# A change to a kernel

A Trainium2 kernel in raw Bass. Each change is traced through the code before it is run; then its result is given, and at the end why.

## The inputs

From the reference program:

~~~python
D_MODEL = 1024
BATCH = 1
SEQ = 256
DEPTH = 1
MIX_WIDTH = D_MODEL
POOL_WIDTH = MIX_WIDTH // 2
POOL_WINDOWS = (2, 4, 8, 16)
N_POOL_GROUPS = len(POOL_WINDOWS)
POOL_GROUP_DIM = POOL_WIDTH // N_POOL_GROUPS
ATTN_WIDTH = MIX_WIDTH - POOL_WIDTH
HEAD_DIM = 64
N_ATTN_HEADS = ATTN_WIDTH // HEAD_DIM
DILATED_BRANCHES = ((128, 1), (512, 4), (2048, 16))
ATTN_BLOCK = 128
IN_WIDTH = POOL_WIDTH + 3 * ATTN_WIDTH
N_REL_BUCKETS = 32
REL_MAX_EXACT = N_REL_BUCKETS // 2
REL_MAX_DISTANCE = 2048
N_EXPERTS = 32
TOP_K = 4
D_EXPERT = D_MODEL
SWIGLU_LIMIT = 7.0
SWIGLU_ALPHA = 1.702
MOE_BLOCK = 128
PLE_DIM = 256
NORM_EPS = 1e-6
NEG_INF = -1e30
DEPTH_2 = 2
N_A_LAYERS = DEPTH_2 // 2
N_B_LAYERS = DEPTH_2 - N_A_LAYERS
LRU_WIDTH = D_MODEL
LRU_HEADS = 8
LRU_BLOCK = LRU_WIDTH // LRU_HEADS
CONV_WIDTH = 4
LRU_C = 8.0
ATTN_HEADS = 16
ATTN_HEAD_DIM = 64
ATTN_WIDTH_2 = ATTN_HEADS * ATTN_HEAD_DIM
Q_BLOCK = 128
PEER_HEADS = 8
PEER_NKEYS = 128
PEER_TOPK = 16
PEER_QDIM = 256
def setup_inputs(seed=0):
    out = dict(first_inputs(seed))
    for name, value in second_inputs(seed + 1).items():
        if name != "x":
            out[name + "_2"] = value
    return out
def setup_inputs(seed=0):
    import zlib
    import numpy as np
    out = dict(_drawn_inputs(seed))
    spreads = {}
    factors = {'b_gate_up': 8.0,
     'b_down': 8.0,
     'g_ple': 6.614,
     'norm_mix_2': 5.139,
     'a_b_r_2': 8.0,
     'a_b_i_2': 8.0,
     'kv_norm_2': 14.609,
     'norm_ffn_2': 35.966,
     'norm_ple_2': 64.0,
     'final_norm_2': 8.045}
    for name, (base, spread) in spreads.items():
        noise = np.random.default_rng([zlib.crc32(name.encode()), seed]).standard_normal(out[name].shape)
        drawn = base * np.exp(spread * noise) if base else spread * noise
        out[name] = __import__('jax').numpy.asarray(drawn.astype(out[name].dtype))
    for name, factor in factors.items():
        out[name] = (out[name] * factor).astype(out[name].dtype)
    return out
~~~

## The kernel

This version passes the check below. Parts that the changes do not touch are left out, as marked.

~~~python
from contextlib import ExitStack
import numpy as np
import concourse.bass as bass
import concourse.mybir as mybir
F32 = mybir.dt.float32
F32R = mybir.dt.float32r
BF16 = mybir.dt.bfloat16
I32 = mybir.dt.int32
U32 = mybir.dt.uint32
ACT = mybir.ActivationFunctionType
ALU = mybir.AluOpType
AX_X = mybir.AxisListType.X
P = 128
T = 256
D = 1024
DT = D // P
TT = T // P
W = DT * T
# ... lines 19 to 38 left out
ROWS = 10
ROW = 2 * D
# ... lines 41 to 48 left out
BIG = 16 * ROW
# ... lines 50 to 56 left out
ASK, ASK_COPY, SCORE, SCORE_KEEP = (45, 49), (49, 53), (49, 53), (50, 54)
TOKENS, CHOOSE = 54, 51
TAIL_TICKS = 9
# ... lines 60 to 66 stand in the diff
C_INV = 6 * P
C_COLS = C_INV + 4 * PAD
PARAMS = {}
# ... lines 70 to 87 left out
    hot = (bucket(np.maximum(dist, 0))[None, :] == np.arange(32)[:, None]).astype(np.float32)
    return base, np.ascontiguousarray(np.broadcast_to(mask, (P, SPAN))), hot
def plan():
# ... lines 91 to 97 stand in the diff
            ("ask0_", 8), ("keys0_", 1), ("ask1_", 8), ("keys1_", 1))),
    ):
        first[name] = n
        n += chunks
# ... lines 102 to 108 stand in the diff
    return now
def by_tanh(f, t):
    return 1 <= f <= TT and t // SHARES in TANH_UNITS
class Tally:
    def __init__(self, eng, sem):
        self.eng, self.sem, self.n, self.turns = eng, sem, 0, 0
    def mark(self, ins):
        ins.then_inc(self.sem, 1)
        self.n += 1
        return self.n
    def wait(self, n=None):
        self.eng.wait_ge(self.sem, self.turns + (self.n if n is None else n))
    def link(self, ins):
        self.mark(ins)
        self.wait()
    def enter(self, turn, per, begin=0):
# ... lines 125 to 128 left out
def program(nc, io, out):
    first = plan()
    with ExitStack() as ctx:
        def sb(name, shape, dt=F32):
            return ctx.enter_context(nc.sbuf_tensor(name, shape, dt))
        def sem(name):
            return ctx.enter_context(nc.semaphore(name))
        big = sb("big", [P, BIG])
        ring = sb("ring", [P, RING, SLOT])
        xT = sb("xT", [P, W])
        hT = sb("hT", [P, W])
        mT = sb("mT", [P, W])
# ... lines 141 to 146 left out
        ps = ctx.enter_context(nc.psum_tensor("ps", [P, 8, BANK], F32))
# ... lines 148 to 155 left out
        def tile(buf, c, n=T):
            return buf[:, c * n:(c + 1) * n]
        def half(bank, e):
            return ps[:, bank + e // 2, (e % 2) * T:(e % 2 + 1) * T]
        w_loaded = [sem(f"w_loaded{k}") for k in range(RING)]
        w_used = sem("w_used")
        x_loaded = [sem(f"x_loaded{k}") for k in range(4)]
        con_loaded, par_loaded = sem("con_loaded"), sem("par_loaded")
        attn_loaded, bias_loaded = sem("attn_loaded"), sem("bias_loaded")
        x_ready, h_ready = sem("x_ready"), sem("h_ready")
        sq_ready, ss_done, rms_ready = sem("sq_ready"), sem("ss_done"), sem("rms_ready")
        eps_ready, p_loaded = sem("eps_ready"), sem("p_loaded")
        dve_step, act_step = sem("dve_step"), sem("act_step")
        names = (
# ... lines 170 to 174 left out
            "gate_ready conv_ready yg_ready lam_in lam_exp ri_ready lru_exp lru_e lru_sqrt gated_ready "
            "pq_ready scores_kept tok_ready idx_ready cv_ready cv_exp dots_ready gelu_ready coef_ready "
            "diags_ready rows_used x_turned x_kept xk_ready rms_kept hs_ready h_turned hd_act hd_dve gate_kept "
            "k_copied k_turned k2_ready v2_ready q_copied q_turned q2_ready "
            "z_done ln_ready spm_ready rc_done arg_ready w_exp a_ready o_done o_ready tile_done scored sq_tile ss_tile rt_tile gates_done sums_in sq_summed root_turned col_ready early_used late_used "
            "out_ready out_stored moe_step gu_used dn_used"
        ).split()
        S = {n: sem(n) for n in names}
# ... lines 183 to 188 stand in the diff
        TAIL = MOE_CHUNKS * MOE_COLS
        tail = big[:, TAIL:BIG]
        q1, k1, v1 = (tail[:, k * 1024:(k + 1) * 1024] for k in range(3))
# ... lines 192 to 199 left out
        prob = [hT[:, k * SPAN:(k + 1) * SPAN] for k in range(2)]
        probT = [hT[:, (2 + k) * SPAN:(3 + k) * SPAN] for k in range(2)]
# ... lines 202 to 215 left out
        m_x = tail[:, 0:MW]
        m_h2 = tail[:, 1024:1024 + MW]
        m_gu = tail[:, 2048:3072]
# ... lines 219 to 225 stand in the diff
        sq_sums = small[:, 2048:2048 + T]
        w_ri = big[:, (ROWS - 1) * ROW:ROWS * ROW]
        CHAIN = ROWS * ROW
        at = lambda a, n: big[:, CHAIN + a:CHAIN + a + n]
        k2, v2, q2 = at(0, 2 * D), at(2 * D, 2 * D), at(4 * D, D)
        scr, gatebuf = at(5 * D, D), at(6 * D, D)
        a_buf, sp_buf, w_buf, spm_buf = at(7 * D, D), at(8 * D, D), at(9 * D, D), at(10 * D, 4 * P)
        pq2 = at(7 * D, 2 * D)
        early = [at(k * D, D) for k in (0, 1, 2, 3, 4, 7, 8, 9, 10, 11)]
        late = early
# ... lines 236 to 244 stand in the diff
        def narrow(bank, c):
# ... lines 246 to 254 stand in the diff
            return buf.rearrange("p (c t) -> p c t", c=DT)[:, 4 * b:4 * b + 4, tt * P:(tt + 1) * P]
        sv, si, sif = small[:, 0:32], small[:, 32:64].bitcast(U32), small[:, 64:96]
        cand, cand2, p_tmp = small[:, 96:352], small[:, 352:608], small[:, 608:736]
# ... lines 258 to 265 left out
        def rows(n):
            return big[:, n % ROWS * ROW:(n % ROWS + 1) * ROW]
# ... lines 268 to 289 left out
        def _(sync):
# ... lines 291 to 293 left out
            def load(n, src, cols=SLOT, rows=P):
                free(n)
                sync.dma_start(ring[0:rows, n % RING, 0:cols], src).then_inc(w_loaded[n % RING], 16)
            def dense(seg, w, halves=1):
                for h in range(halves):
                    for c in range(DT):
                        load(first[seg] + h * DT + c, w[c * P:(c + 1) * P, h * SLOT:(h + 1) * SLOT])
# ... lines 301 to 303 left out
            def gate_up(e, n=None):
                for k in range(0, GU_CHUNKS, 2):
                    if n is not None:
                        sync.wait_ge(S["gu_used"], n * GU_CHUNKS + (k + 2 - GU_CHUNKS))
                    sync.dma_start(moe_pair(k), io["w_gate_up"][e, k // 2, :, :]).then_inc(moe_loaded[k // 2], 16)
# ... lines 309 to 314 left out
            def last_down(n):
                for k in range(0, DN_CHUNKS, 2):
                    sync.wait_ge(S["gu_used"], n * GU_CHUNKS + (k + 2))
                    sync.dma_start(moe_pair(k), io["w_down"][EXPERTS - 1, k // 2, :, :]).then_inc(moe_loaded[k // 2], 16)
# ... lines 319 to 329 left out
            def x_part(k):
                sync.dma_start(tile(xT, k, 512), io["x"][:, k * 512:(k + 1) * 512]).then_inc(x_loaded[k], 16)
# ... lines 332 to 335 left out
            sync.dma_start(par[:, :], io["params"]).then_inc(par_loaded, 16)
# ... lines 337 to 341 left out
            sync.dma_start(con[:, :], io["consts"]).then_inc(con_loaded, 16)
            w_in(2)
            sync.dma_start(cmask, io["reach"]).then_inc(attn_loaded, 16)
            sync.dma_start(hot, io["hot"]).then_inc(attn_loaded, 16)
            sync.dma_start(relb, io["rel_bias"]).then_inc(attn_loaded, 16)
            for n in range(3, DT):
                w_in(n)
            sync.dma_start(moe_bias, io["b_gate_up"]).then_inc(bias_loaded, 16)
            sync.dma_start(r_bias, io["b_router"].partition_broadcast(P)).then_inc(bias_loaded, 16)
# ... lines 351 to 356 left out
            load(first["w_router"], io["w_router"], DT * EXPERTS)
            load(first["b_down"], io["b_down"], rows=EXPERTS)
            sync.dma_start(pT[:, :], io["p0"]).then_inc(p_loaded, 16)
            for c in range(2):
                load(first["proj0"] + c, io["w_ple_proj"][c * P:(c + 1) * P, :])
# ... lines 362 to 368 left out
                    expert_weights(level)
            first_gate(range(PLE_EARLY, DT))
# ... lines 371 to 380 stand in the diff
                c, z = k % DT, k // DT
                sync.dma_start(early[k], io["w_kv"][c * P:(c + 1) * P, z * SLOT:(z + 1) * SLOT]).then_inc(early_loaded, 16)
            dense("wqa", io["peer_w_q"][0], 2)
            def ple_chain(q):
                if q == 0:
                    sync.wait_ge(w_used, first["proj0"] + 2)
                    sync.dma_start(pT[:, :], io["p2"][0]).then_inc(p_loaded, 16)
                for c in range(2):
                    load(first[f"proj_{q}"] + c, io["ple_w_proj"][0][c * P:(c + 1) * P, :])
                dense(f"ple_{q}", io["ple_w_gate"][0])
            w, keys = io["peer_w_q"][1], io["sub_keys"][1]
# ... lines 392 to 404 left out
            sync.dma_start(pT[:, :], io["p2"][1]).then_inc(p_loaded, 16)
# ... lines 406 to 410 left out
            sync.dma_start(hd2, io["final_row"].partition_broadcast(P)).then_inc(bias_loaded, 16)
# ... lines 412 to 418 left out
        def _(pe):
# ... lines 420 to 428 left out
            def dense(n, src, bank, ready=None, at=0, between=None, cs=range(DT)):
                for c in cs:
                    if ready is not None:
                        pe.wait_ge(ready, at + c + 1)
                    w = chunk(n + c - cs[0])
                    for e in range(DT):
                        last = pe.matmul(half(bank, e), w[:, e * P:(e + 1) * P], src(c),
                                         start=(c == 0 and e % 2 == 0), stop=(c == DT - 1), skip_group_check=True)
                    last.then_inc(w_used, 1)
                    if between:
                        between(c)
            hsrc = lambda c: tile(hT, c)
            msrc = lambda c: tile(mT, c)
# ... lines 442 to 450 left out
            for c in range(DT):
                pe.wait_ge(h_ready, c + 1)
# ... lines 453 to 460 left out
            def scores(h):
                lo = 64 * (h % 2)
                q, k = tile(q1, h // 2), tile(k1, h // 2)
                if h == 0:
                    pe.wait_ge(S["qk_ready"], 2)
                    pe.wait_ge(S["u_copied"], 6)
                if h >= 2:
                    pe.wait_ge(S["prob_ready"], h - 1)
                pe.matmul(ps[:, 4 + h % 2, 0:P], q[lo:lo + DH, 0:P], k[lo:lo + DH, 0:P], start=True, stop=True)
                pe.matmul(ps[:, 4 + h % 2, P:SPAN], q[lo:lo + DH, P:T], k[lo:lo + DH, 0:T], start=True, stop=True)\
                    .then_inc(S["score_done"], 1)
# ... lines 472 to 692 left out
            def one_tile(seg, src, tt, bank, cs=range(DT), ready=None, at=0, between=()):
                for c in cs:
                    if ready is not None:
                        pe.wait_ge(ready, at + c + 1)
                    w = chunk(first[seg] + c)
                    for e in range(DT):
                        last = pe.matmul(ps[:, bank + e // 4, (e % 4) * P:(e % 4 + 1) * P], w[:, e * P:(e + 1) * P],
                                         src(c)[:, tt * P:(tt + 1) * P], start=(c == 0 and e % 4 == 0),
                                         stop=(c == DT - 1), skip_group_check=True)
                    if tt:
                        last.then_inc(w_used, 1)
                    elif c == DT - 1:
                        last.then_inc(S["tile_done"], 1)
                    for after, piece in between:
                        if c == after:
                            piece()
            def tile_sums(j):
                tt = j % TT
                pe.wait_ge(S["sq_summed"], j - FINAL + 1)
                pe.matmul(ps[:, sums_bank[j], 0:P], ones, sq_sums[:, tt * P:(tt + 1) * P], start=True, stop=True)\
                    .then_inc(S["ss_tile"], 1)
# ... lines 714 to 720 left out
            def gate_inputs(k, tt):
# ... lines 722 to 724 left out
                last.then_inc(S["gates_done"], 1)
            def plain_sums(j):
                tt = j % TT
                pe.wait_ge(S["sq_tile"], 2 * j + 2)
                pe.wait_ge(x_ready, 8)
# ... lines 730 to 740 left out
            one_tile("ple0", hsrc, 1, 6, ready=h_ready, at=2 * DT, between=[(3, lru_sums)])
            one_tile("a_x", hsrc, 0, 4, ready=h_ready, at=3 * DT, between=[(3, lambda: weighted_sums(LRU + 1))])
            one_tile("a_x", hsrc, 1, 6, ready=h_ready, at=4 * DT,
                     between=[(2, lambda: tile_sums(FINAL)), (3, lambda: tile_sums(FINAL + 1))])
# ... lines 745 to 751 left out
                for k in range(2):
                    pe.wait_ge(S["ri_ready"], (k + 1) * DT)
                    gate_inputs(k, 1)
# ... lines 755 to 763 stand in the diff
                blocks = lambda c: slice(c * P, (c + 1) * P)
                def ple_chunk(k):
                    if q < TT:
# ... lines 767 to 770 left out
                def stationary(seg, src, bank, cs):
                    for c in cs:
                        w = ple_chunk(2 + c) if seg == "ple_" else chunk(first[f"{seg}{q}"] + c)
                        for z in range(2):
                            last = pe.matmul(ps[:, bank + z, :], src[:, blocks(c)], w[:, z * BANK:(z + 1) * BANK],
                                             start=(c == 0), stop=(c == DT - 1), skip_group_check=True)
                        last.then_inc(ple_used if seg == "ple_" else w_used, 1)
                def key_value(z, src, bank, cs):
                    for c in cs:
# ... lines 780 to 796 left out
                def turn(i, bank):
                    pe.wait_ge(S["hs_ready"], turn_no(q, i) + 1)
                    turned(scr, bank).then_inc(S["h_turned"], 1)
# ... lines 800 to 812 left out
                if q == LAST:
                    if t == TURN:
                        pe.wait_ge(S["xk_ready"], update(q, 0) + 1)
                        turned(xk[:, tt * D:(tt + 1) * D], A).then_inc(S["h_turned"], 1)
# ... lines 817 to 848 left out
                if t == KEY_TURN:
                    pe.wait_ge(S["k_copied"], 2 * q + 2)
                    turned(scr, B).then_inc(S["k_turned"], 1)
# ... lines 852 to 855 left out
                if t == QUERY_TURN:
                    pe.wait_ge(S["q_copied"], 2 * q + 2)
                    pe.wait_ge(S["v2_ready"], 2 * q + 2)
                    turned(scr, A).then_inc(S["q_turned"], 1)
                for g in range(GROUPS):
# ... lines 861 to 874 left out
                    if t == HEADS + GROUP * g + SUMS:
# ... lines 876 to 878 left out
                        for b in range(2):
                            z = ps[:, bank + b, 0:2 * n * P].rearrange("p (i j t) -> p i j t", i=2, j=n)
                            two_heads = slice(2 * b, 2 * b + 2)
                            last = pe.matmul(z[:, :, tt, :], ntri, spm[:, two_heads, :], start=False, stop=True,
                                             skip_group_check=True)
                            if tt:
                                pe.matmul(z[:, :, 0, :], ntri, sp_all[:, two_heads, 0, :], start=False, stop=True,
                                          skip_group_check=True)
                                last = pe.matmul(z[:, :, 0, :], nones, spm[:, two_heads, :], start=False, stop=True,
                                                 skip_group_check=True)
# ... lines 889 to 904 left out
                for z in range(2):
                    if two(ASK[z]):
                        if t == ASK[0]:
                            gained(2, 4, 4)
                        if t == ASK[1]:
                            pe.wait_ge(S["pq_ready"], 8 + 4 * q + 2)
# ... lines 911 to 917 left out
                if t == SCORE[1]:
                    pe.wait_ge(S["pq_ready"], 8 + 4 * q + 4)
# ... lines 920 to 929 left out
            def scores(z, tt):
                pe.wait_ge(S["pq_ready"], 4 * z + 2 * tt + 2)
                for hp in range(8):
                    last = pe.matmul(ps[:, score_bank(z, tt) + hp // 4, (hp % 4) * P:(hp % 4 + 1) * P],
                                     asked(z, tt)[:, hp * P:(hp + 1) * P], keys0[z][:, hp * P:(hp + 1) * P],
                                     start=True, stop=True)
                last.then_inc(S["scored"], 1)
# ... lines 937 to 949 left out
            def picks(f, t):
                for k in range(f * PHASE + t * SHARE, f * PHASE + (t + 1) * SHARE):
                    pe.wait_ge(S["diags_ready"], k + 1)
                    for z in range(2):
                        last = pe.matmul(ps[:, out_bank(f) + z, :], diagonal(k),
                                         rows(k)[:, D + z * BANK:D + (z + 1) * BANK],
                                         start=(k % PHASE == 0), stop=((k + 1) % PHASE == 0), skip_group_check=True)
                    last.then_inc(S["rows_used"], 1)
            def first_queries(g, cs):
                for c in cs:
# ... lines 960 to 991 stand in the diff
                    if t == begin and tt == 1:
                        pe.wait_ge(S["idx_ready"], PH // 2)
                    if begin <= t < begin + DT:
                        one_tile("wqb", hsrc, tt, ask_bank(1, tt), cs=[t - begin])
                    if t == begin + DT + 1:
                        scores(1, tt)
# ... lines 998 to 1014 left out
        def _(act):
            step = Tally(act, act_step)
            def squares(k):
                for j in range(4):
                    if k:
                        act.wait_ge(x_ready, 4 * (k - 1) + j + 1)
                    else:
                        act.wait_ge(x_loaded[j], 16)
                    act.activation(tile(mT, j, 512), tile(xT, j, 512), ACT.Square).then_inc(sq_ready, 1)
# ... lines 1024 to 1029 left out
            for b in range(2):
                act.copy(tile(k1, b, 512), ps[:, 4 + b, :]).then_inc(S["qk_ready"], 1)
            def exps(h):
                act.wait_ge(S["biased"], h + 1)
                n = stat1[:, 6 * (h % 8):6 * (h % 8) + 6]
                p = prob[h % 2]
                act.activation(p[:, 0:P], p[:, 0:P], ACT.Exp, bias=n[:, 0:1], accum_out=n[:, 2:3])
                act.activation(p[:, P:SPAN], p[:, P:SPAN], ACT.Exp, bias=n[:, 1:2], accum_out=n[:, 3:4])\
                    .then_inc(S["prob_exp"], 1)
            def copy_pt(h):
# ... lines 1040 to 1042 left out
                act.copy(probT[h % 2], ps[:, 6, 0:SPAN]).then_inc(S["pt_ready"], 1)
# ... lines 1044 to 1049 left out
            for g in range(4):
                act.activation(tile(mT, g), half(0, g), ACT.Copy, scale=col("pool_scale", g)).then_inc(S["mix_ready"], 1)
# ... lines 1052 to 1059 left out
            for j in range(4):
                act.wait_ge(x_ready, j + 1)
                act.activation(tile(mT, j, 512), tile(xT, j, 512), ACT.Square).then_inc(sq_ready, 1)
            act.wait_ge(ss_done, 2)
            act.activation(rs[:, 0:T], ps[:, 7, 0:T], ACT.Sqrt, scale=1.0 / D, bias=eps[:, 0:1]).then_inc(rms_ready, 1)
# ... lines 1065 to 1074 left out
            def expert_pass(level):
                base = EXPERTS * level
                def gathered(n):
                    act.wait_ge(S["gathered"], n + 1)
                    act.copy(m_x, ps[:, G_X, :]).then_inc(S["xg_ready"], 1)
                def outputs(n):
# ... lines 1081 to 1083 left out
                    act.copy(m_y, ps[:, G_Y, :]).then_inc(S["ytok_ready"], 1)
                def gates_out(n):
# ... lines 1086 to 1088 left out
                    act.copy(m_gateT, ps[:, G_Y, 0:T]).then_inc(S["gates_copied"], 1)
# ... lines 1090 to 1094 left out
                def gate_up_out(n):
# ... lines 1096 to 1098 left out
                    act.copy(tile(m_gu, 0, BANK), ps[:, G_GU, :]).then_inc(S["gu_copied_act"], 1)
# ... lines 1100 to 1129 left out
            def tile_squares(buf, tt, at):
                for b in range(2):
                    act.wait_ge(x_ready, at + 2 * tt + b + 1)
                    act.activation(of_tile(buf, b, tt), of_tile(xT, b, tt), ACT.Square).then_inc(S["sq_tile"], 1)
            def tile_root(j):
                tt = j % TT
                bias = eps[:, 1:2] if LRU <= j < FINAL else eps[:, 0:1]
                act.wait_ge(S["ss_tile"], j + 1)
                act.activation(rs[:, tt * P:(tt + 1) * P], ps[:, sums_bank[j], 0:P], ACT.Sqrt, scale=1.0 / D, bias=bias)\
                    .then_inc(S["rt_tile"], 1)
            def tile_gates(tt):
                if tt:
                    used_through(act, "ple0", 8)
                else:
                    act.wait_ge(S["tile_done"], 1)
# ... lines 1145 to 1154 left out
            for tt in range(TT):
                tile_gates(tt)
                tile_squares(mT, tt, 8)
                tile_root(LRU + tt)
            tile_root(FINAL)
            tile_root(FINAL + 1)
            for tt in range(TT):
                for k, name in enumerate(("b_r", "b_i")):
                    act.wait_ge(S["gates_done"], 2 * tt + k + 1)
                    for h in range(DT):
                        act.activation(tile(lru[2 + k], h)[:, tt * P:(tt + 1) * P], narrow(2 * k, h), ACT.Sigmoid,
# ... lines 1166 to 1168 left out
            for h in range(DT):
                act.activation(tile(lru[4], h), tile(lru[2], h), ACT.Exp, scale=sp[:, 72 + h:73 + h])
                act.activation(tile(lru[5], h), tile(lru[2], h), ACT.Tanh, scale=sp[:, 80 + h:81 + h])\
# ... lines 1172 to 1178 stand in the diff
                else:
                    act.wait_ge(S["tile_done"], 3)
                for b in range(2):
                    act.activation(of_tile(lru[1], b, tt), ps[:, 4 + 2 * tt + b, :].rearrange("p (c t) -> p c t", c=4),
                                   ACT.Gelu_apprx_tanh).then_inc(S["yg_ready"], 1)
            def chain(q, t):
                tt, A, B = q % TT, pair_a(q), pair_b(q)
                n = tt + 1
                x = xk[:, tt * D:(tt + 1) * D]
# ... lines 1188 to 1190 left out
                def square(i):
                    m = update(q, i)
                    act.wait_ge(S["xk_ready"], m + 1)
                    step.link(act.activation(scr, x, ACT.Square, accum_out=ss[:, m:m + 1]))
# ... lines 1195 to 1230 left out
                if t == KEY_COPY:
# ... lines 1232 to 1235 left out
                    for z in range(2):
                        act.copy(halves(scr, z), ps[:, B + z, :]).then_inc(S["k_copied"], 1)
                if t == KEY_KEEP:
                    act.wait_ge(S["k_turned"], q + 1)
                    for z in range(2):
                        act.copy(halves(k2[:, tt * D:(tt + 1) * D], z), ps[:, B + z, :]).then_inc(S["k2_ready"], 1)
# ... lines 1242 to 1246 left out
                if t == QUERY_KEEP:
                    act.wait_ge(S["q_turned"], q + 1)
                    for z in range(2):
                        act.copy(halves(q2, z), ps[:, A + z, :]).then_inc(S["q2_ready"], 1)
                for g in reversed(range(GROUPS)):
# ... lines 1252 to 1266 left out
                    if t == HEADS + GROUP * g + KEEP:
                        act.wait_ge(S["o_done"], no + 1)
                        act.copy(gatebuf[:, 2 * g * P:2 * (g + 1) * P], ps[:, bank, 0:2 * P]).then_inc(S["o_ready"], 1)
# ... lines 1270 to 1273 left out
                for z in range(2):
                    if t == ASK_COPY[z]:
                        used_through(act, f"ask{z}_{q}", 8)
                        for b in range(2):
                            act.copy(halves(pq2[:, z * D:(z + 1) * D], b), ps[:, A + b, :]).then_inc(S["pq_ready"], 1)
                    if t == SCORE_KEEP[z]:
                        used_through(act, f"keys{z}_{q}", 1)
                        act.wait_ge(S["idx_ready"], PH * (q + 2))
                        for b in range(2):
                            act.copy(tile(mT, 2 * z + b, BANK), ps[:, B + b, :]).then_inc(S["scores_kept"], 1)
# ... lines 1284 to 1299 stand in the diff
                act.wait_ge(S["cv_ready"], n + 1)
                u = n % UNITS
                e = cv[:, u * PTOP:(u + 1) * PTOP]
                act.activation(e, e, ACT.Exp, bias=p_nmax[:, u:u + 1], accum_out=p_sum[:, u:u + 1])\
                    .then_inc(S["cv_exp"], 1)
            def share(f, t):
# ... lines 1306 to 1308 left out
                at = slice(k % PICKS, k % PICKS + SHARE)
# ... lines 1310 to 1313 left out
                act.wait_ge(S["coef_ready"], n + 1)
                for k in range(n * SHARE, (n + 1) * SHARE):
                    if k >= DIAGS:
# ... lines 1317 to 1330 stand in the diff
                    for n, piece in chosen(f, t):
# ... lines 1332 to 1341 stand in the diff
                        act.wait_ge(S["x_turned"], tt + 1)
                        for z in range(2):
                            act.copy(xk[:, tt * D + z * BANK:tt * D + (z + 1) * BANK], ps[:, 4 + z, :])\
# ... lines 1345 to 1350 left out
        def _(dve):
            step = Tally(dve, dve_step)
            link, mark = step.link, step.mark
            def norm(k, gains, dsts=(hT,), sem_=h_ready):
# ... lines 1355 to 1360 left out
            def add_to_x(seg, chunks):
                used_through(dve, seg, chunks)
                for b in range(4):
                    dve.tensor_tensor(tile(xT, b, 512), ps[:, b, :], tile(xT, b, 512), ALU.add).then_inc(x_ready, 1)
# ... lines 1365 to 1367 left out
            for c in range(DT):
                dve.wait_ge(x_loaded[c // 2], 16)
                dve.tensor_scalar(tile(hT, c), tile(xT, c), col("g_mix", c), None, ALU.mult).then_inc(S["u_ready"], 1)
# ... lines 1371 to 1375 left out
            for c in range(DT):
                dve.tensor_tensor(tile(mT, c), tile(hT, c), rs[:, T:2 * T], ALU.mult).then_inc(h_ready, 1)
# ... lines 1378 to 1431 left out
            for c in range(DT):
                dve.wait_ge(x_ready, c // 2 + 1)
                dve.tensor_scalar(tile(hT, c), tile(xT, c), col("g_ffn", c), None, ALU.mult).then_inc(S["u_ready"], 1)
# ... lines 1435 to 1462 left out
            def routed_gates():
                for tt in range(TT):
# ... lines 1465 to 1471 left out
                    for k in range(1, TOP_K):
                        ins = dve.scalar_tensor_tensor(gm, hot_k(k), gate[:, k:k + 1], gm, op0=ALU.mult, op1=ALU.add)
# ... lines 1474 to 1565 left out
            for tt in range(TT):
                for b in range(2):
                    dve.tensor_tensor(of_tile(xT, b, tt), wide_tile(G_OUT, b, tt), of_tile(xT, b, tt), ALU.add)\
                        .then_inc(x_ready, 1)
# ... lines 1570 to 1576 stand in the diff
                tt = j % TT
                here, at = slice(tt * P, (tt + 1) * P), slice(T + tt * P, T + (tt + 1) * P)
                dve.wait_ge(S["rt_tile"], j + 1)
                link(dve.reciprocal(rs[:, at], rs[:, here]))
                for c in range(DT):
                    dst = xT if move_x else hT
                    ins = dve.scalar_tensor_tensor(tile(dst, c)[:, here], tile(xT, c)[:, here], gain(c), rs[:, at],
                                                   op0=ALU.mult, op1=ALU.mult)
                    if not move_x:
                        ins.then_inc(h_ready, 1)
                    elif c % 4 == 3:
                        ins.then_inc(x_ready, 1)
            def gated_embed(tt):
                for b in range(2):
# ... lines 1591 to 1593 left out
                    dve.tensor_tensor(of_tile(xT, b, tt), m, of_tile(xT, b, tt), ALU.add).then_inc(x_ready, 1)
# ... lines 1595 to 1625 left out
            def conv(tt):
                here = slice(tt * P, (tt + 1) * P)
                if tt:
                    used_through(dve, "a_x", 8)
                else:
                    dve.wait_ge(S["tile_done"], 2)
# ... lines 1632 to 1636 left out
                for back in range(1, CONV):
                    w = lambda c: col("conv_w", (3 - back) * DT + c)
                    for c in range(DT):
                        step.wait(marks[c])
                        if tt:
                            begin = tile(lru[0], c)[:, P:P + back]
# ... lines 1643 to 1645 left out
                        ins = dve.scalar_tensor_tensor(rest, narrow(4 + 2 * tt, c)[:, 0:P - back], w(c), rest,
                                                       op0=ALU.mult, op1=ALU.add)
                        if back < CONV - 1:
                            marks[c] = mark(ins)
# ... lines 1650 to 1659 left out
            for b in range(4):
                dve.wait_ge(S["ri_ready"], 3 * DT + 2 * b + 2)
                mark(dve.tensor_tensor(tile(lru[3], b, 512), tile(lru[3], b, 512), tile(lru[0], b, 512), ALU.mult))
# ... lines 1663 to 1697 stand in the diff
                link(dve.match_replace(tmp, vals[:, 0:8], src, -3e38))
                link(dve.max(vals[:, 8:16], tmp))
                link(dve.max_index(idx[:, 8:16], vals[:, 8:16], tmp))
# ... lines 1701 to 1707 stand in the diff
                    src = mT[:, hp * P:(hp + 1) * P]
                at = slice(half_ * PTOP, (half_ + 1) * PTOP)
                top16(sv[:, at], si[:, at], src, p_tmp)
            def best_pairs(n):
                u = n % UNITS
                vals = cv[:, u * PTOP:(u + 1) * PTOP]
                mark(dve.tensor_copy(sif, si))
# ... lines 1715 to 1736 left out
            def choose(n, piece):
                if piece < 2:
                    best_keys(n, piece)
                elif piece == 2:
                    best_pairs(n)
                else:
                    rows_of(n)
            def share(f, t):
# ... lines 1745 to 1749 left out
                for k in range(n * SHARE, (n + 1) * SHARE):
                    dve.wait_ge(rows_loaded[k % ROWS], 16 * (k // ROWS + 1))
                    r = rows(k)[:, 0:D]
                    ins = dve.scalar_tensor_tensor(r, r, 1.0, tok, op0=ALU.mult, op1=ALU.mult,
# ... lines 1754 to 1784 left out
            def chain(q, t):
# ... lines 1786 to 1791 left out
                def add(bank):
                    for z in range(2):
                        ins = dve.tensor_tensor(halves(x, z), ps[:, bank + z, :], halves(x, z), ALU.add)
# ... lines 1795 to 1800 left out
                def scale(i):
                    dve.tensor_scalar(scr, x, rms(i), None, ALU.mult).then_inc(S["hs_ready"], 1)
# ... lines 1803 to 1820 left out
                if t == GATED:
                    for z in range(2):
                        dve.wait_ge(S["gate_kept"], 2 * q + z + 1)
                        link(dve.tensor_tensor(halves(gatebuf, z), ps[:, B + z, :], halves(gatebuf, z), ALU.mult))
                        ins = dve.tensor_tensor(halves(x, z), halves(gatebuf, z), halves(x, z), ALU.add)
# ... lines 1826 to 1838 left out
                if t == VALUE_KEEP:
                    used_through(dve, f"kv{q}", 16 if q else 16 - EARLY)
                    for z in range(2):
                        dve.tensor_copy(halves(v2[:, tt * D:(tt + 1) * D], z), ps[:, A + z, :]).then_inc(S["v2_ready"], 1)
# ... lines 1843 to 1860 left out
                if t == ADD3:
                    used_through(dve, f"bo{q}", 8)
                    add(A)
                if t == SCALE3:
# ... lines 1865 to 1873 stand in the diff
                    if f:
                        chain(f - 1, t)
            for t in range(TAIL_TICKS):
                chain(3, t)
        @block.gpsimd
        def _(pool):
# ... lines 1880 to 1889 left out
                pool.dma_start(dst[:, P:SPAN], skew[:, P - 1:P - 1 + T]).then_inc(S["toep_loaded"], 16)
            for n in range(2 * UNITS):
                pool.wait_ge(S["idx_ready"], n + 1)
# ... lines 1893 to 1900 stand in the diff
                        .then_inc(rows_loaded[k % ROWS], 16)
def kernel(**inputs):
# ... lines 1903 to 1908 left out
    def by_partition(w, blocks):
        e, rows, width = w.shape
        return w.reshape(e, rows // (blocks * P), blocks, P, width).transpose(0, 1, 3, 2, 4)\
            .reshape(e, rows // (blocks * P), P, blocks * width)
# ... lines 1913 to 1951 left out
    io = {k: nc.dram_tensor(f"in_{k}", v.shape, mybir.dt.from_np(v.dtype), kind="ExternalInput").ap()
# ... lines 1953 to 1958 left out
~~~

## The check

Each version is built for the chip and then run in the instruction-level simulator with its race detector on. The run must end, and the outputs must be finite and agree with the reference within bounds. A version can fail by a data race, a semaphore race, a deadlock, NaN or inf, wrong values, a read of memory that it has not written, or a refusal by the build. The simulator fills memory that was never written with NaN and refuses most reads of bytes that still belong to an earlier tile.

## Change 1, to the kernel above

~~~diff
--- before.py
+++ after.py
@@ -60,7 +60,12 @@
 TANH_UNITS = 3, 4
 GELU_CUBE, GELU_SLOPE = 0.044715, (2.0 / np.pi) ** 0.5
 LAST, LAST_PROJ = PHASES - 1, 40
-ASK_HERE, ASK_HERE_COPY, ASK_NEXT, ASK_NEXT_COPY = 0, 8, 16, 24
+FIRST_NEXT, ASK_HERE, ASK_NEXT = 0, 11, 19
+FIRST_CHOICES = {0: (1, 2), 1: (1, 3), 2: (2, 0), 4: (2, 1), 6: (2, 2), 8: (2, 3), 10: (3, 0), 12: (3, 1), 14: (3, 2),
+                 16: (3, 3), 21: (4, 0), 22: (4, 1), 23: (4, 2), 24: (4, 3), 26: (5, 0), 28: (5, 1), 30: (5, 2),
+                 32: (5, 3), 34: (6, 0), 36: (6, 1), 38: (6, 2), 40: (6, 3), 42: (7, 0), 44: (7, 1), 45: (7, 2), 47: (7, 3),
+                 50: (8, 0), 51: (8, 1), 53: (8, 2), 54: (8, 3), 56: (9, 0), 58: (9, 1), 60: (9, 2), 62: (9, 3)}
+QUERY_GROUPS = (range(0, 4), range(4, 8))
 EARLY = 10
 PLE_EARLY = 5
 C_IDENT, C_ONES, C_TRIU, C_NTRI, C_NONES, C_IOTA = (P * k for k in range(6))
@@ -91,7 +96,7 @@
     first, n = {}, 0
     for name, chunks in (
         ("w_in", 16), ("w_pool", 1), ("w_out", 8), ("w_router", 1), ("b_down", 1), ("proj0", 2), ("ple0", 8),
-        ("a_x", 8), ("a_y", 8), ("a_out", 8),
+        ("a_x", 8), ("a_y", 8),
         ("wqa", 8), ("wqb", 8),
         *((f"{name}{q}", chunks) for q in range(TT) for name, chunks in (
             ("proj_", 2), ("ple_", 8), ("kv", 16 - EARLY * (q == 0)), ("bq", 8), ("bo", 8),
@@ -102,7 +107,7 @@
     return first
 def chosen(f, t):
     if f == 0:
-        return [(2 + t // 8, t % 8 // 2)] if t % 2 == 0 else []
+        return [FIRST_CHOICES[t]] if t in FIRST_CHOICES else []
     now = [(PH * f + 2 + j // 4, j % 4) for j in range(24) if int(1.75 * j) == t]
     if f < PHASES - 1 and CHOOSE <= t < CHOOSE + 8:
         now.append((PH * (f + 1) + (t - CHOOSE) // 4, (t - CHOOSE) % 4))
@@ -183,6 +188,7 @@
         moe_loaded = [sem(f"moe_loaded{k}") for k in range(MOE_CHUNKS // 2)]
         keys_loaded, gates_loaded = sem("keys_loaded"), sem("gates_loaded")
         early_loaded, late_loaded = sem("early_loaded"), sem("late_loaded")
+        a_out_loaded, a_out_used = [sem(f"a_out_loaded{k}") for k in range(2)], sem("a_out_used")
         rows_loaded = [sem(f"rows_loaded{k}") for k in range(ROWS)]
         def used_through(eng, seg, chunks):
             eng.wait_ge(w_used, first[seg] + chunks)
@@ -219,7 +225,8 @@
         m_y = tail[:, 3072:3584]
         m_g, m_u, m_sig, m_h = (tail[:, 5120 + MW * k:5120 + MW * (k + 1)] for k in range(4))
         G_X, G_GU, G_Y, G_OUT = 0, 1, 3, 4
-        lru = [big[:, k * W:(k + 1) * W] for k in range(8)]
+        lru = [big[:, k * W:(k + 1) * W] for k in range(6)]
+        a_out = [big[:, 6 * ROW + c * D:6 * ROW + (c + 1) * D] for c in range(DT)]
         sp, edge = small[:, 0:96], small[:, 96:120]
         both_gains, sum_gains = small[:, 120:128], small[:, 128:136]
         sum_weights = small[:, 1024:2048]
@@ -236,9 +243,8 @@
         xk, hd, hd2 = hT, xT[:, 0:D], xT[:, D:2 * D]
         g_arg, g_rest = (small[:, 3456 + SHARE * k:3456 + SHARE * (k + 1)] for k in range(2))
         ss, rt, rr = (small[:, 3400 + 16 * k:3416 + 16 * k] for k in range(3))
-        sq5 = lru[2]
         PLE, LRU, FINAL, FFN = 0, 2, 4, 6
-        sums_bank = (7, 6, 4, 6, 0, 1, 7, 6)
+        sums_bank = (7, 6, 4, 6, 0, 1, 7, 4)
         def wide_tile(bank, b, tt):
             at = ps[:, bank + 2 * b:bank + 2 * b + 2, :].rearrange("p k (h t) -> p (k h) t", h=2)
             return at[:, :, tt * P:(tt + 1) * P]
@@ -246,9 +252,9 @@
             return ps[:, bank + c // 4, (c % 4) * P:(c % 4 + 1) * P]
         keys0 = (scr, gatebuf)
         def asked(z, tt):
-            return scr if z else big[:, (ROWS - 2) * ROW + tt * D:(ROWS - 2) * ROW + (tt + 1) * D]
+            return scr if z else (big[:, 5 * ROW:5 * ROW + D], mT[:, D:2 * D])[tt]
         def ask_bank(z, tt):
-            return ((4, 2), (4, 0))[z][tt]
+            return ((4, 4), (4, 0))[z][tt]
         def score_bank(z, tt):
             return ((0, 4), (4, 0))[z][tt]
         def of_tile(buf, b, tt):
@@ -371,10 +377,15 @@
             sync.wait_ge(x_ready, 8)
             for k, gate in enumerate(("w_r", "w_i")):
                 sync.dma_start(w_ri[:, k * D:(k + 1) * D], io[gate]).then_inc(gates_loaded, 16)
+            def out_weights(part, cs):
+                for c in cs:
+                    sync.dma_start(a_out[c], io["a_w_out"][c * P:(c + 1) * P, :]).then_inc(a_out_loaded[part], 16)
+            out_weights(0, range(0, 6))
             dense("a_x", io["a_w_in"])
             for c in range(DT):
                 load(first["a_y"] + c, io["a_w_in"][c * P:(c + 1) * P, SLOT:2 * SLOT])
-            dense("a_out", io["a_w_out"])
+            sync.wait_ge(S["gates_done"], 4)
+            out_weights(1, range(6, DT))
             for z in range(2):
                 sync.dma_start(keys0[z], io["sub_keys"][0][:, z * SLOT:(z + 1) * SLOT]).then_inc(keys_loaded, 16)
             for k in range(EARLY):
@@ -755,9 +766,23 @@
             one_tile("a_y", hsrc, 0, 4, between=[(4, second_gates)])
             one_tile("a_y", hsrc, 1, 6)
             pe.wait_ge(S["ri_ready"], 3 * DT)
-            one_tile("a_out", msrc, 0, 0, ready=S["gated_ready"])
+            def out_tile(tt, cs):
+                for c in cs:
+                    pe.wait_ge(S["gated_ready"], tt * DT + c + 1)
+                    pe.wait_ge(a_out_loaded[c // 6], (96, 32)[c // 6])
+                    for e in range(DT):
+                        last = pe.matmul(ps[:, 2 * tt + e // 4, (e % 4) * P:(e % 4 + 1) * P], a_out[c][:, e * P:(e + 1) * P],
+                                         tile(mT, c)[:, tt * P:(tt + 1) * P], start=(c == 0 and e % 4 == 0),
+                                         stop=(c == DT - 1), skip_group_check=True)
+                    if tt:
+                        last.then_inc(a_out_used, 1)
+                    elif c == DT - 1:
+                        last.then_inc(S["tile_done"], 1)
+            out_tile(0, range(DT))
             pe.wait_ge(S["ri_ready"], 4 * DT)
-            one_tile("a_out", msrc, 1, 2, ready=S["gated_ready"], at=DT, between=[(2, lambda: tile_sums(FFN))])
+            out_tile(1, range(0, 3))
+            tile_sums(FFN)
+            out_tile(1, range(3, 4))
             def chain(q, t):
                 tt, A, B = q % TT, pair_a(q), pair_b(q)
                 n = tt + 1
@@ -960,32 +985,37 @@
                     if g == 0:
                         pe.wait_ge(h_ready, 5 * DT + c + 1)
                     w = chunk(first["wqa"] + c)
-                    for e in range(4):
-                        last = pe.matmul(ps[:, ask_bank(0, 0) + g, e * P:(e + 1) * P],
-                                         w[:, (4 * g + e) * P:(4 * g + e + 1) * P], tile(hT, c)[:, 0:P],
-                                         start=(c == 0 and e == 0), stop=(c == DT - 1), skip_group_check=True)
+                    for e in QUERY_GROUPS[g]:
+                        last = pe.matmul(ps[:, ask_bank(0, 0) + e // 4, (e % 4) * P:(e % 4 + 1) * P],
+                                         w[:, e * P:(e + 1) * P], tile(hT, c)[:, 0:P],
+                                         start=(c == 0 and e % 4 == 0), stop=(c == DT - 1), skip_group_check=True)
                 if cs[-1] == DT - 1:
                     last.then_inc(S["tile_done"], 1)
             def first_scores(g):
                 pe.wait_ge(S["pq_ready"], g + 1)
-                for hp in range(4 * g, 4 * g + 4):
-                    last = pe.matmul(ps[:, score_bank(0, 0) + g, (hp % 4) * P:(hp % 4 + 1) * P],
+                for hp in QUERY_GROUPS[g]:
+                    last = pe.matmul(ps[:, score_bank(0, 0) + hp // 4, (hp % 4) * P:(hp % 4 + 1) * P],
                                      asked(0, 0)[:, hp * P:(hp + 1) * P], keys0[0][:, hp * P:(hp + 1) * P],
                                      start=True, stop=True)
                 last.then_inc(S["scored"], 1)
             first_queries(0, range(DT))
-            tile_sums(FFN + 1)
             pe.wait_ge(keys_loaded, 32)
             first_queries(1, range(0, 2))
             first_scores(0)
             first_queries(1, range(2, DT))
-            pe.wait_ge(h_ready, 7 * DT)
-            one_tile("wqa", hsrc, 1, ask_bank(0, 1), cs=range(0, 2))
+            out_tile(1, range(4, 5))
             first_scores(1)
+            out_tile(1, range(5, DT))
             tokens(0)
-            one_tile("wqa", hsrc, 1, ask_bank(0, 1), cs=range(2, DT))
-            scores(0, 1)
+            pe.wait_ge(x_ready, 20)
+            tile_sums(FFN + 1)
             for t in range(TICKS):
+                if t == FIRST_NEXT:
+                    pe.wait_ge(h_ready, 7 * DT)
+                if FIRST_NEXT <= t < FIRST_NEXT + DT:
+                    one_tile("wqa", hsrc, 1, ask_bank(0, 1), cs=[t - FIRST_NEXT])
+                if t == FIRST_NEXT + DT + 1:
+                    scores(0, 1)
                 for tt, begin in ((0, ASK_HERE), (1, ASK_NEXT)):
                     if t == begin and tt == 0:
                         pe.wait_ge(S["scores_kept"], 2)
@@ -1172,7 +1202,7 @@
                     .then_inc(S["lru_exp"], 1)
             for b in range(4):
                 act.wait_ge(S["lru_e"], b + 1)
-                act.activation(tile(lru[6], b, 512), tile(lru[5], b, 512), ACT.Sqrt).then_inc(S["lru_sqrt"], 1)
+                act.activation(tile(lru[2], b, 512), tile(lru[5], b, 512), ACT.Sqrt).then_inc(S["lru_sqrt"], 1)
             for tt in range(TT):
                 if tt:
                     used_through(act, "a_y", 8)
@@ -1284,16 +1314,20 @@
             def queries(z, tt):
                 if tt:
                     used_through(act, ("wqa", "wqb")[z], DT)
-                elif z:
+                else:
                     act.wait_ge(S["tile_done"], 7)
                 if z:
                     act.wait_ge(S["scored"], 3 + tt)
                 for b in range(2):
-                    if z == tt == 0:
-                        act.wait_ge(S["tile_done"], 5 + b)
                     act.copy(tile(asked(z, tt), b, BANK), ps[:, ask_bank(z, tt) + b, :]).then_inc(S["pq_ready"], 1)
+            def first_queries():
+                for g, es in enumerate(QUERY_GROUPS):
+                    act.wait_ge(S["tile_done"], 5 + g)
+                    at = slice(es[0] * P, (es[-1] + 1) * P)
+                    src = ps[:, ask_bank(0, 0) + es[0] // 4, es[0] % 4 * P:(es[-1] % 4 + 1) * P]
+                    act.copy(asked(0, 0)[:, at], src).then_inc(S["pq_ready"], 1)
             def keep(z):
-                act.wait_ge(S["scored"], 1 + 2 * z + 2)
+                act.wait_ge(S["scored"], 3 + 2 * z)
                 for b in range(2):
                     act.copy(tile(mT, 2 * z + b, BANK), ps[:, score_bank(z, 1) + b, :]).then_inc(S["scores_kept"], 1)
             def exps(n):
@@ -1317,14 +1351,12 @@
                         act.wait_ge(S["rows_used"], k + 1 - DIAGS)
                     act.activation(diagonal(k), ident, ACT.Copy, scale=coef[:, k % PICKS:k % PICKS + 1])\
                         .then_inc(S["diags_ready"], 1)
-            for tt in range(TT):
-                tile_squares(sq5, tt, 16)
-                tile_root(FFN + tt)
-            queries(0, 0)
+            tile_squares(mT, 0, 16)
+            tile_root(FFN)
+            first_queries()
             exps(0)
-            exps(1)
-            queries(0, 1)
-            keep(0)
+            tile_squares(mT, 1, 16)
+            tile_root(FFN + 1)
             for f in range(PHASES):
                 for t in range(TICKS):
                     share(f, t)
@@ -1332,10 +1364,14 @@
                         if piece == 3:
                             exps(n)
                     if f == 0:
-                        for tt, at in ((0, ASK_HERE_COPY), (1, ASK_NEXT_COPY)):
-                            if t == at:
+                        if t == FIRST_NEXT + DT:
+                            queries(0, 1)
+                        if t == FIRST_NEXT + DT + 2:
+                            keep(0)
+                        for tt, begin in ((0, ASK_HERE), (1, ASK_NEXT)):
+                            if t == begin + DT:
                                 queries(1, tt)
-                        if t == ASK_NEXT_COPY + 2:
+                        if t == ASK_NEXT + DT + 2:
                             keep(1)
                     if f == 0 and t in (6 * SHARES + 1, 7 * SHARES + 1):
                         tt = t // SHARES - 6
@@ -1570,7 +1606,7 @@
             def sum_blocks(j):
                 tt = j % TT
                 dve.wait_ge(S["sq_tile"], 2 * (j if j < FINAL else j - 2) + 2)
-                blocks = (sq5 if j >= FFN else mT).rearrange("p (c t) -> p t c", c=DT)
+                blocks = mT.rearrange("p (c t) -> p t c", c=DT)
                 dve.tensor_reduce(sq_sums[:, tt * P:(tt + 1) * P], blocks[:, tt * P:(tt + 1) * P, :], AX_X, ALU.add)\
                     .then_inc(S["sq_summed"], 1)
             def tile_norm(j, gain, move_x=False):
@@ -1663,35 +1699,38 @@
             for b in range(4):
                 dve.wait_ge(S["lru_exp"], 2 * b + 2)
                 a, th = tile(lru[4], b, 512), tile(lru[5], b, 512)
-                link(dve.tensor_tensor(tile(lru[6], b, 512), a, a, ALU.mult))
-                dve.scalar_tensor_tensor(th, tile(lru[6], b, 512), 1.0, th, op0=ALU.add, op1=ALU.mult)\
+                link(dve.tensor_tensor(tile(lru[2], b, 512), a, a, ALU.mult))
+                dve.scalar_tensor_tensor(th, tile(lru[2], b, 512), 1.0, th, op0=ALU.add, op1=ALU.mult)\
                     .then_inc(S["lru_e"], 1)
             def gated(c, tt):
                 here = slice(tt * P, (tt + 1) * P)
                 dve.wait_ge(S["yg_ready"], 2 * tt + c // 4 + 1)
-                dve.tensor_tensor(tile(mT, c)[:, here], tile(lru[7], c)[:, here], tile(lru[1], c)[:, here], ALU.mult)\
+                dve.tensor_tensor(tile(mT, c)[:, here], tile(lru[0], c)[:, here], tile(lru[1], c)[:, here], ALU.mult)\
                     .then_inc(S["gated_ready"], 1)
             for b in range(4):
                 dve.wait_ge(S["lru_sqrt"], b + 1)
-                link(dve.tensor_tensor(tile(lru[3], b, 512), tile(lru[3], b, 512), tile(lru[6], b, 512), ALU.mult))
+                link(dve.tensor_tensor(tile(lru[3], b, 512), tile(lru[3], b, 512), tile(lru[2], b, 512), ALU.mult))
                 for c in (2 * b, 2 * b + 1):
-                    mark(dve.tensor_tensor_scan(tile(lru[7], c), tile(lru[4], c), tile(lru[3], c), 0.0,
+                    mark(dve.tensor_tensor_scan(tile(lru[0], c), tile(lru[4], c), tile(lru[3], c), 0.0,
                                                 ALU.mult, ALU.add))
                 step.wait()
                 for c in (2 * b, 2 * b + 1):
                     gated(c, 0)
             for c in range(DT):
                 gated(c, 1)
-            for tt in range(TT):
+            def add_recurrent(tt):
                 if tt:
-                    used_through(dve, "a_out", 8)
+                    dve.wait_ge(a_out_used, DT)
                 else:
                     dve.wait_ge(S["tile_done"], 4)
                 for b in range(2):
                     dve.tensor_tensor(of_tile(xT, b, tt), ps[:, 2 * tt + b, :].rearrange("p (c t) -> p c t", c=4),
                                       of_tile(xT, b, tt), ALU.add).then_inc(x_ready, 1)
                 sum_blocks(FFN + tt)
+            def ffn_norm(tt):
                 tile_norm(FFN + tt, lambda c: col("norm_ffn", c))
+            add_recurrent(0)
+            ffn_norm(0)
             def top16(vals, idx, src, tmp):
                 link(dve.max(vals[:, 0:8], src))
                 mark(dve.max_index(idx[:, 0:8], vals[:, 0:8], src))
@@ -1701,7 +1740,7 @@
             def best_keys(n, half_):
                 f, hp = n // PH, 2 * (n % PH) + half_
                 if f == 0:
-                    dve.wait_ge(S["scored"], hp // 4 + 1 if hp < 8 else 4)
+                    dve.wait_ge(S["scored"], 4 if hp >= DT else [hp in es for es in QUERY_GROUPS].index(True) + 1)
                     src = ps[:, score_bank(hp // 8, 0) + hp % 8 // 4, (hp % 4) * P:(hp % 4 + 1) * P]
                 else:
                     dve.wait_ge(S["scores_kept"], 4 * (f - 1) + 2 * (hp // 8) + 2)
@@ -1865,9 +1904,12 @@
                     scale(2)
                 if t == GAIN3:
                     gain(2, B, (hd, "norm_ffn", DT))
-            for n in range(2):
-                for piece in range(4):
-                    choose(n, piece)
+            for piece in range(4):
+                choose(0, piece)
+            for piece in range(2):
+                choose(1, piece)
+            add_recurrent(1)
+            ffn_norm(1)
             for f in range(PHASES):
                 for t in range(TICKS):
                     share(f, t)
@@ -1893,8 +1935,10 @@
                 for k in range(n * PTOP, (n + 1) * PTOP):
                     if k >= ROWS:
                         pool.wait_ge(S["rows_used"], k + 1 - ROWS)
-                    elif k == ROWS - 2:
-                        pool.wait_ge(S["scored"], 3)
+                    elif k == 5:
+                        pool.wait_ge(S["scored"], 2)
+                    elif k == 6:
+                        pool.wait_ge(a_out_used, DT)
                     at = k % PICKS
                     pool.indirect_dma_start(out=rows(k), out_offset=None, in_=io[f"uv{n // UNITS}"],
                                             in_offset=bass.IndirectOffsetOnAxis(ap=rows_at[:, at:at + 1], axis=0))\
~~~

### Trace

Step 1, the hunks in order.
- Constants: FIRST_NEXT=0, ASK_HERE=11, ASK_NEXT=19, FIRST_CHOICES, QUERY_GROUPS.
- `plan`: "a_out" leaves the ring numbering. `chosen(0,t)` becomes a lookup.
- Semaphores `a_out_loaded[2]` and `a_out_used` are added.
- `lru` shrinks to 6. `a_out` takes big 12288..20480.
- `sq5` is removed; `sums_bank[7]` goes 6 to 4.
- `asked(0,0)` is big 10240..11264, `asked(0,1)` is mT[1024:2048], `ask_bank(0,1)` is 4.
- sync: direct DMAs of a_w_out in two parts.
- PE: `out_tile` split around queries and scores; wqa for tile 1 moves into ticks 0..7.
- ACT: Sqrt writes lru[2]; new `first_queries`; squares go to mT.
- DVE: lru[6]→lru[2], lru[7]→lru[0]; `add_recurrent` and `ffn_norm` split; choices reordered.
- pool: row 5 waits scored 2, row 6 waits a_out_used 8.

Step 2, ring numbering. `a_out` no longer goes through `load`, `chunk` or `w_used`. Its only printed `used_through` is replaced by `dve.wait_ge(a_out_used, DT)`, so later indices shift equally for loader, PE and waiters.

Step 3, a_out loads. ROW is 2048, so chunk c starts at 12288+1024c. Chunks 0..5 end at 18432, where `w_ri` begins. They follow `sync.wait_ge(x_ready, 8)`, the guard that w_ri already has after the last MoE add. Chunks 6 and 7 overwrite w_ri after gates_done 4, which counts two gates for two tiles, the last from `second_gates`. Is that a cycle? All eight a_y loads precede the sync wait, and second_gates runs inside a_y tile 0, so it is not. Six DMAs give 96 and two give 32. PE waits exactly those full totals, and the Trainium skill (DMA: Bandwidth & Descriptors) says only the full count means landed.

Step 4, lru[2] reuse. DVE overwrites block b after `lru_exp` 2b+2. That increment rides on Tanh, and Exp read the same tile before it on ACT. ACT is strict FIFO per the TensorE page of the Trainium skill. Sqrt writes block b after `lru_e`, carried by the DVE read of lru[2]. DVE rereads after lru_sqrt. Ordered.

Step 5, lru[0] as scan output. Its readers are the gate matmuls and `lru[3] *= lru[0]`. Block 3 of that product waited ri_ready 32, hence all gates. The first `link` in the next loop waits for the whole step count, before any scan. `gated` reads after `step.wait()`. Closed.

Step 6, squares in mT. Tile 0 waits x_ready 17 and 18. The count is 8 after MoE, 12 after the embed, 16 after move_x. 17 follows tile_done 4, so `out_tile(0)` has read those columns; PE may still read tile-1 columns, which are disjoint. Tile 1 waits 19 and 20, after a_out_used 8, hence after every PE read of mT. Then `queries(0,1)` writes mT[1024:2048]: did DVE finish summing? `tile_root(7)` waits ss_tile, whose matmul waited sq_summed 4. Yes.

Step 7, cycle check at the start. PE: out_tile(1) c=0..2, tile_sums(6), c=3, queries g0 (tile_done 5), part of g1, first_scores(0), rest of g1 (6), c=4, first_scores(1), c=5..7, tokens(0), x_ready 20, tile_sums(7). ACT: squares 0, root 6, two query copies, exps(0), squares 1, root 7. DVE: add 0, norm 0, choose(0), half of choose(1), add 1, norm 1. choose(0) needs scored 1, which needs pq_ready 1, already given by ACT; its exp needs tile_done 6, which PE reaches without DVE. add 1 needs a_out_used 8, which PE reaches after pq_ready 2. tile_sums(7) then needs only sq_summed 4. No cycle in printed lines. The body of tokens is left out.

Step 8, banks. tile_sums(6) writes bank 7; sq_summed 3 follows all `gated`, hence yg_ready 4, so ACT has read bank 7. First queries use 4 and 5 and scores 0 and 1, while out_tile(1) keeps its accumulation in 2 and 3; its `start` is only at c=0 of each bank, so splitting it loses no partial sum. Scores overwrite 0 and 1 after h_ready 48, which follows add_recurrent(0). tile_sums(7) writes bank 4 after pq_ready 1 has been met. wqa tile 1 overwrites bank 4 after h_ready 56, which follows rt_tile 8. DVE has read 2 and 3 before x_ready 20, before any pick. tokens' bank is left out; in the earlier order it ran between two parts of an open accumulation in 2 and 3.

Step 9, ticks.
- PE wqa at 0..7, ACT copy at t=8 (pq_ready 4), scores(0,1) at t=9 (scored 3), keep(0) at t=10 (scores_kept 2), PE wait for 2 at t=11.
- wqb tile 0 at 11..18 (tile_done 7), copy at 19 (pq 6), scores at 20 (scored 4).
- wqb tile 1 at 19..26 into bank 0 after idx_ready 4; unit 3 finishes at t=16.
- Copy at 27 (pq 8), scores at 28 (scored 5), keep(1) at 29. That keep overwrites asked(0,1), read before scored 3.
- `queries(1,0)` writes scr over keys0[0] only after scored 3.

Step 10, choices. Units 0 and 1 need scored 1; units 2 and 3 need scored 2. Unit 4 starts at t=21 and needs 4. Completions fall at t=1, 8, 16, 24, 32, 40, 47, 54, 62 for units 1..9, each ahead of its use if a unit spans eight ticks. ACT's exps uses the same table at piece 3; exps(1) moves to t=1 beside (1,3). Unit 8 reads scores_kept 2 at t=50, long after keep(0).

Step 11, gathers. Rows 0..4 cover lru[0..4], last read by DVE before idx_ready 1. Row 5 covers asked(0,0), read before scored 2. Rows 6..9 are exactly a_out 0..7, guarded by a_out_used 8. The old row-8 wait went with the old asked location.

Step 12, reordered scratch. choose(0) now runs before sum_blocks(7). sv, si, sif, cand, cand2 and p_tmp fill small 0..736, while sq_sums is 2048..2304. sp and edge are finished by then. Addresses of cv, coef, rows_at and tok are left out, so an overlap there cannot be settled.

Step 13, operand forms. The ACT source `ps[:, 4+g, 0:512]` is one bank and its destination is 512 wide. out_tile slices are 128 wide. Legal.

Step 14, weighing. No printed line shows a fault. The riskiest new accesses are gathers over a_out, closed by `pool.wait_ge(a_out_used, DT)`, and the a_out load over w_ri, closed by the gates_done 4 wait. Remaining doubt is hidden scratch and the tokens body. The forecast is a pass.

Verdict before the run: it passes the check (chance of passing: 77 in 100).

### Result

The version passed the check. It also gave the right result on a Trainium2 chip.

## Why change 1 passed

A near version deadlocked:

~~~text
DeadlockException: Deadlock detected!
simulate(): machine quiescent with 25 timeline(s) still parked — deadlock:
  Core 0: DVE waits for PL, PL waits for DVE.
  The program has branches, so an instruction said to be still to come may never run.
  Core 0: DVE is stuck at I-12017 (TensorScalarPtr, kernel.py:1791): rows_loaded8 (Sem251) is 192 and must be >= 208. PL I-15434 (DMACopy, kernel.py:1942) would add 16, but comes 2 instructions after I-15431, where PL is stuck; 38 more instructions would add to it.
  Core 0: PL is stuck at I-15431 (EventSemaphore, just 
~~~

From that version to this one:

~~~diff
--- before.py
+++ after.py
@@ -64,5 +64,6 @@
 FIRST_CHOICES = {0: (1, 2), 1: (1, 3), 2: (2, 0), 4: (2, 1), 6: (2, 2), 8: (2, 3), 10: (3, 0), 12: (3, 1), 14: (3, 2),
                  16: (3, 3), 21: (4, 0), 22: (4, 1), 23: (4, 2), 24: (4, 3), 26: (5, 0), 28: (5, 1), 30: (5, 2),
-                 32: (5, 3), 34: (6, 0), 36: (6, 1), 38: (6, 2), 40: (6, 3), 42: (7, 0), 44: (7, 1), 45: (7, 2), 47: (7, 3)}
+                 32: (5, 3), 34: (6, 0), 36: (6, 1), 38: (6, 2), 40: (6, 3), 42: (7, 0), 44: (7, 1), 45: (7, 2), 47: (7, 3),
+                 50: (8, 0), 51: (8, 1), 53: (8, 2), 54: (8, 3), 56: (9, 0), 58: (9, 1), 60: (9, 2), 62: (9, 3)}
 QUERY_GROUPS = (range(0, 4), range(4, 8))
 EARLY = 10
~~~

The easiest break is the hand-written schedule. `chosen(0, t)` now returns only what `FIRST_CHOICES` holds, so every unit or piece that neither the choices before the phases nor later phases supply must be in it. Units 0 and 1 start before the phases: `choose(0, piece)`, two pieces of `choose(1, piece)`, then entries 0 and 1. With PH = 8 (its line is left out, inferred), phase 1 supplies units from `PH * f + 2` = 10. Units 8 and 9 therefore come from the line `50: (8, 0), ... 62: (9, 3)` alone.

The near version lacks exactly that line. Pool takes units in order, each behind `pool.wait_ge(S["idx_ready"], n + 1)`. DVE waits for `16 * (k // ROWS + 1)` on `rows_loaded[k % ROWS]`. The message names rows_loaded8 at 192, needing 208: k = 128 gives slot 8 and 16 * 13 = 208. With 16 picks a unit, k = 128 is the first pick of unit 8. Pool is parked likely on idx_ready 9, since the message is cut there. In the near version DVE never chooses unit 8 or 9: its next choice is unit 10 in phase 1, and that comes only after its wait for the rows of k = 128. The deciding rule is from the code: each index is produced before the same engine waits for its rows.

The trace in hindsight. The forecast was right. Step 10 decided it: its completions at 1, 8, 16, 24, 32, 40, 47, 54 and 62 for units 1 to 9 recount correctly, and the 54 and 62 are what the near version lacks. It left a condition, "if a unit spans eight ticks"; the message fits 16 picks a unit, and the pass shows that the schedule completes. Step 8 left the bank of `tokens` open, step 7 its body, and step 12 the addresses of cv, coef, rows_at and tok; all rested on left-out lines. The simulator pass found no race or deadlock from them, and the chip run gave the right result.

To carry over. When a computed schedule becomes a hand-written table, list every unit and piece that it must supply up to the first one the next phase supplies, and check that each is produced before the same engine waits on what depends on it.
